# A change to a kernel

A Trainium2 kernel in raw Bass. Each change is traced through the code before it is run; then its result is given, and at the end why.

## The inputs

From the reference program:

~~~python
D_MODEL = 1024
BATCH = 1
SEQ = 512
DEPTH = 1
HEAD_DIM = 64
A_HEADS = 8
A_WIDTH = A_HEADS * HEAD_DIM
DECAY_LORA = 64
ICLR_LORA = 64
GATE_LORA = 160
GN_EPS = 64e-5
B_HEADS = 8
B_WIDTH = B_HEADS * HEAD_DIM
MOBA_BLOCK = 256
MOBA_TOP_K = 3
MOBA_Q_CHUNK = 16
FFN_HIDDEN = ((8 * D_MODEL // 3 + 255) // 256) * 256
RMS_EPS = 1e-6
SHIFT_WIDTH = 3 * A_WIDTH + DECAY_LORA + ICLR_LORA + GATE_LORA
PROJ_WIDTH = SHIFT_WIDTH + 3 * B_WIDTH + 2 * D_MODEL
kernel_name = "hybrid_rwkv7_moba_gated_block"
_drawn_inputs = setup_inputs
def setup_inputs(seed: int = 0) -> dict:
    key = jax.random.key(seed)
    ks = jax.random.split(key, 22)
    L = DEPTH
    f32 = jnp.float32
    def nrm(k, shape, scale):
        return jax.random.normal(k, shape, f32) * scale
    return {
        "x": nrm(ks[0], (BATCH, SEQ, D_MODEL), 1.0),
        "norm_mix_g": 1.0 + nrm(ks[1], (L, D_MODEL), 0.02),
        "w_in": nrm(ks[2], (L, D_MODEL, PROJ_WIDTH), D_MODEL ** -0.5),
        "mu_shift": jax.random.uniform(ks[3], (L, SHIFT_WIDTH), f32),
        "w0": jax.random.uniform(ks[4], (L, A_WIDTH), f32, -6.0, 0.0),
        "w_decay_up": nrm(ks[5], (L, DECAY_LORA, A_WIDTH), 0.5 * DECAY_LORA ** -0.5),
        "a0": nrm(ks[6], (L, A_WIDTH), 0.5),
        "w_iclr_up": nrm(ks[7], (L, ICLR_LORA, A_WIDTH), ICLR_LORA ** -0.5),
        "w_gate_up": nrm(ks[8], (L, GATE_LORA, A_WIDTH), GATE_LORA ** -0.5),
        "k_k": 0.85 + nrm(ks[9], (L, A_WIDTH), 0.05),
        "k_a": 1.0 + nrm(ks[10], (L, A_WIDTH), 0.05),
        "r_k": nrm(ks[11], (L, A_HEADS, HEAD_DIM), 0.1),
        "ln_x_w": 1.0 + nrm(ks[12], (L, A_WIDTH), 0.02),
        "ln_x_b": nrm(ks[13], (L, A_WIDTH), 0.02),
        "w_up_a": nrm(ks[14], (L, A_WIDTH, D_MODEL), A_WIDTH ** -0.5),
        "w_up_b": nrm(ks[15], (L, B_WIDTH, D_MODEL), B_WIDTH ** -0.5),
        "w_o": nrm(ks[16], (L, D_MODEL, D_MODEL), D_MODEL ** -0.5),
        "norm_ffn_g": 1.0 + nrm(ks[17], (L, D_MODEL), 0.02),
        "w_ffn_in": nrm(ks[18], (L, D_MODEL, 2 * FFN_HIDDEN), D_MODEL ** -0.5),
        "w_ffn_out": nrm(ks[19], (L, FFN_HIDDEN, D_MODEL), FFN_HIDDEN ** -0.5),
        "norm_final_g": 1.0 + nrm(ks[20], (D_MODEL,), 0.02),
    }
def setup_inputs(seed=0):
    import zlib
    import numpy as np
    out = dict(_drawn_inputs(seed))
    spreads = {}
    factors = {'norm_mix_g': 3.801,
     'w_decay_up': 7.212,
     'k_k': 27.079,
     'k_a': 3.041,
     'ln_x_w': 61.998,
     'ln_x_b': 59.278,
     'norm_ffn_g': 11.659,
     'norm_final_g': 8.763}
    for name, (base, spread) in spreads.items():
        noise = np.random.default_rng([zlib.crc32(name.encode()), seed]).standard_normal(out[name].shape)
        drawn = base * np.exp(spread * noise) if base else spread * noise
        out[name] = __import__('jax').numpy.asarray(drawn.astype(out[name].dtype))
    for name, factor in factors.items():
        out[name] = (out[name] * factor).astype(out[name].dtype)
    return out
~~~

## The kernel

This version passes the check below. Parts that the changes do not touch are left out, as marked.

~~~python
from contextlib import ExitStack
import concourse.bass as bass
from concourse import mybir
F32 = mybir.dt.float32
F32R = mybir.dt.float32r
U32 = mybir.dt.uint32
ALU = mybir.AluOpType
ACT = mybir.ActivationFunctionType
AX = mybir.AxisListType
P = 128
D = 1024
T = 512
KD = D // P
TT = T // P
HD = 64
AW = 512
NP_ = AW // P
NH = AW // HD
# ... lines 19 to 61 left out
def build(nc, x, norm_mix_g, w_in, mu_shift, w0, w_decay_up, a0, w_iclr_up, w_gate_up, k_k, k_a, r_k,
# ... lines 63 to 67 left out
    with ExitStack() as ctx:
        at = [(nc.sbuf_base + 31) // 32 * 32]
# ... lines 70 to 79 left out
        PS = ctx.enter_context(nc.psum_tensor("PS", [P, 8, 512], F32))
# ... lines 81 to 91 left out
        at[0] = (at[0] + ROW - 1) // ROW * ROW
# ... lines 93 to 102 left out
        at[0] = base
        lmix = sb("lmix", [P, 3, 512])
        assert at[0] <= mixers
        at[0] = base
        stage = sb("stage", [P, 2, NP_, T])
        at[0] = mixers
# ... lines 109 to 113 left out
        at[0] = mixers
        MT_rb = sb("MT_rb", [P, NH, 2, P])
        LK_rk = sb("LK_rk", [P, NH, 2, P])
        v_at = at[0]
        at[0] = mixers
# ... lines 119 to 124 left out
        at[0] = gate_at
# ... lines 126 to 132 left out
        at[0] = lora_at
        V_tok = sb("V_tok", [P, AW])
# ... lines 135 to 138 left out
        kkE_R = sb("kkE_R", [P, NP_, TT, 2, P])
# ... lines 140 to 149 left out
        at[0] = base
        sq = sb("sq", [P, NP_, T])
        kk = sb("kk", [P, NP_, T])
        at[0] = scratch
        sg = sb("sg", [P, NP_, T])
        X = sb("X", [P, NP_, T])
        at[0] = scratch
        Mfull = sb("Mfull", [P, NP_, 2, TT, P])
        inverse_at = at[0]
        at[0] = scratch
        Tc = sb("Tc", [P, NP_, 2, TT, QB])
        TTc = sb("TTc", [P, NP_, 2, TT, QB])
        U_sb = sb("U_sb", [P, NH, HD])
        TmT = sb("TmT", [P, NH, P])
        S_sb = sb("S_sb", [P, NP_, HD])
        S_tmp = sb("S_tmp", [P, NP_, HD])
        assert at[0] <= inverse_at
        at[0] = inverse_at
# ... lines 168 to 170 left out
        at[0] = inverse_at
        PR = sb("PR", [P, 2, 4, P])
        G_sb = PR[:, 0].rearrange("p h (two d) -> p (h two) d", two=2)
# ... lines 174 to 181 left out
        at[0] = top
        V_b = sb("V_b", [P, TT, AW])
        at[0] = top
        aT = sb("aT", [P, NP_, T])
        at[0] = mixers
# ... lines 187 to 194 left out
        at[0] = B_tok_at
        alibi = sb("alibi", [P, 2, T])
        assert at[0] <= kkE_at
        at[0] = kkE_at
# ... lines 199 to 202 left out
        at[0] = mixed
# ... lines 204 to 208 left out
        at[0] = base
# ... lines 210 to 216 left out
        at[0] = mix_end
        gates = sb("gates", [P, KD, 2, T])
        assert at[0] <= top
        at[0] = base
        xn2 = sb("xn2", [P, TT, D])
        junk2 = sb("junk2", [P, D])
        at[0] = base
# ... lines 224 to 364 left out
        def cols(bank, shape, **k):
            return PS[:, bank, :].rearrange(shape, **k)
# ... lines 367 to 506 left out
        def _(pool):
# ... lines 508 to 546 left out
            def rows(p):
                if p == 0:
                    pool.wait_ge(gmid_ready, 1)
                pool.tensor_tensor(gg[:, p, 0:TT - 1], kkE_R[:, p, 0:TT - 1, 1, P - 1], gmid[:, p, 1:TT], ALU.mult)\
# ... lines 551 to 553 left out
                pool.tensor_tensor(kkE_R[:, p, :, 1, :], by_chunk(rkvT[:, p, :]), kkE_R[:, p, :, 1, :], ALU.mult)\
# ... lines 555 to 570 left out
            pool.memset(TmT[:], 0.0).then_inc(T_zeros, 1)
            pool.wait_ge(rk_ready, NP_)
            pool.memset(MT_rb[:, :, 1, :], 0.0)
            pool.memset(LK_rk[:], 0.0).then_inc(score_zeros, 1)
            def place_T(c):
# ... lines 576 to 584 left out
                for q in range(NQ):
# ... lines 586 to 589 left out
                    link(pool.tensor_copy(TmT[r, :, r].rearrange("i (b a) j -> i b a j", b=2),
# ... lines 591 to 639 left out
        def _(act):
# ... lines 641 to 705 left out
            def exps(p):
# ... lines 707 to 710 left out
                act.activation(kkE_R[:, p, :, 1, :], by_chunk(X[:, p, :]), ACT.Exp, scale=-CDEC)
                act.activation(Kt[:, p, :], X[:, p, :], ACT.Exp, scale=CDEC)
                act.activation(kkE_R[:, p, :, 0, :], by_chunk(sg[:, p, :]), ACT.Exp, scale=-CDEC).then_inc(E_ready, 1)
# ... lines 714 to 729 left out
            def tokens(c):
                for i, (dst, bank) in enumerate(((V_tok, 2), (B_tok, 3), (K_tok, 0))[0:3 if c < TT - 1 else 1]):
# ... lines 732 to 735 left out
                    act.activation(dst[:], PS[:, bank, :], ACT.Copy).then_inc(tok_ready, 1)
            def join_32(c, half):
# ... lines 738 to 742 left out
                act.activation(TmT[lo, :, hi], PS[lo, 6 + half, 256:512].rearrange("p (h c) -> p h c", c=QB),
                               ACT.Copy).then_inc(T_ready, 1)
            def join_64(c, half):
                act.wait_ge(zz_mm, 4 * c + 2 + half + 1)
                act.activation(TmT[0:HD, 4 * half:4 * half + 4, HD:P],
                               PS[0:HD, 6 + half, 0:256].rearrange("p (h d) -> p h d", d=HD), ACT.Copy)\
                   .then_inc(T_ready, 1)
            def minus_u(c):
                for half in range(2):
# ... lines 752 to 755 left out
                    act.activation(U_sb[:, 4 * half:4 * half + 4, :],
# ... lines 757 to 915 left out
        def _(dve):
# ... lines 917 to 992 left out
            def key_rows(p):
                dve.wait_ge(kk_ready, p + 1)
                dve.wait_ge(E_ready, p + 1)
                e = kkE_R[:, p, :, 0, :]
# ... lines 997 to 1017 left out
            def scores(c):
                if c == 0:
                    dve.wait_ge(score_zeros, 1)
                for q in range(8):
# ... lines 1022 to 1025 left out
                    dst = (MT_rb if q < 4 else LK_rk)[:, h:h + 2]
# ... lines 1027 to 1040 left out
            def state_g(c):
                for half in range(2):
                    dve.wait_ge(g_mm, 2 * c + half + 1)
                    dve.tensor_copy(G_sb[:, 4 * half:4 * half + 4, :],
# ... lines 1045 to 1048 left out
            def state(c):
# ... lines 1050 to 1052 left out
                if c:
                    link(dve.tensor_tensor(S_tmp[:], src, S_sb[:], ALU.add))
                    dve.wait_ge(y_mm, c + 1)
                    dve.tensor_tensor(S_sb[:], S_tmp[:], wide(gg[:, :, c], HD), ALU.mult).then_inc(S_ready, 1)
                else:
                    dve.tensor_tensor(S_sb[:], src, wide(gg[:, :, c], HD), ALU.mult).then_inc(S_ready, 1)
# ... lines 1059 to 1252 left out
        def _(pe):
            def three(out_, a_hi, a_lo, b_hi, b_lo, start, stop):
                pe.matmul(out_, a_hi, b_hi, start=start, stop=False)
                pe.matmul(out_, a_hi, b_lo, start=False, stop=False)
                return pe.matmul(out_, a_lo, b_hi, start=False, stop=stop)
            def project(u, fourth, bank, width=P, act_=(hT_hi, hT_lo), k0=0, nk=KD, fresh=None):
                q = fourth % NSPL
                for k in range(nk):
# ... lines 1261 to 1263 left out
                    ins = three(PS[0:width, bank, :], w_hi[:, q, w], w_lo[:, q, w], act_[0][:, k, :],
# ... lines 1265 to 1299 left out
            def key_products(p):
# ... lines 1301 to 1309 left out
                for c in range(TT):
                    for odd in range(2):
                        r = slice(HD * odd, HD * odd + HD)
                        ins = pe.matmul(PS[:, b + odd, c * P:(c + 1) * P], kkE_R[r, p, c, 0, :],
# ... lines 1314 to 1316 left out
            def scores(c):
# ... lines 1318 to 1329 left out
                for q in range(0, 8, 2):
                    bank_free(q)
                    bank_free(q + 1)
                    for i in range(2):
                        for odd in range(2):
                            r = slice(HD * odd, HD * odd + HD)
                            p = 2 * (q % 4 // 2) + i
                            ins = pe.matmul(PS[:, (q + odd) % 4, i * 2 * P:(i + 1) * 2 * P],
                                            (Bt if q < 4 else Kt)[r, p, cs],
                                            kkE_R[r, p, c, :, :].rearrange("p a b -> p (a b)"),
                                            start=True, stop=True)
                            if i == 1:
                                ins.then_inc(score_mm, 1)
                    if c:
                        fill(c, 0, 2 + q // 2, 1)
            def tokens(c):
                cs = slice(c * P, (c + 1) * P)
                for i, (bank, sd) in enumerate(((2, 7), (3, 8), (0, 5))[0:3 if c < TT - 1 else 1]):
                    pe.wait_ge(score_ready, 8 * c + sd)
                    for p in range(NP_):
                        src = (rkvT[:, 8 + p, cs], Bt[:, p, cs], Kt[:, p, cs])[i]
                        ins = pe.transpose(PS[:, bank, p * P:(p + 1) * P], src, ident[:])
                    ins.then_inc(tok_mm, 1)
            def products_32(c, half):
                lo, hi = slice(HD * half, HD * half + QB), slice(HD * half + QB, HD * half + HD)
                if half == 0:
                    pe.wait_ge(score_ready, 8 * c + 4)
                    if c == 0:
                        pe.wait_ge(t_loaded, 16 * NQ)
                        pe.wait_ge(TTc_ready, 1)
                        pe.wait_ge(vb_ready, TT)
                        pe.wait_ge(bonv_ready, NP_)
                    else:
                        pe.wait_ge(yc_ready, c)
                if c:
                    pe.wait_ge(G_ready, 2 * (c - 1) + half + 1)
                for h in range(NH):
                    ins = pe.matmul(PS[hi, 4 + half, QB * h:QB * h + QB], MT_rb[lo, h, 0, hi], Tc[lo, h % 4, h // 4, c, :],
                                    start=True, stop=True, tile_position=(HD * half, HD * half + QB))
                ins.then_inc(pr_mm, 1)
            def products_64(c, half):
                pe.wait_ge(T_ready, 4 * c + 2)
                for i in range(4):
                    h = 4 * half + i
                    ins = pe.matmul(PS[HD:P, 4 + half, i * HD:i * HD + HD], MT_rb[0:HD, h, 0, HD:P], Tm[0:HD, h, :],
                                    start=True, stop=True)
                ins.then_inc(pr_mm, 1)
            def merge_32(c, half):
                lo, hi = slice(HD * half, HD * half + QB), slice(HD * half + QB, HD * half + HD)
                pe.wait_ge(pr_ready, 4 * c + half + 1)
                if c:
                    pe.wait_ge(U_ready, 2 * (c - 1) + half + 1)
                else:
                    pe.wait_ge(m_odd_ready, NP_)
                if half:
                    pe.wait_ge(fill_ready, 2 * c + 1)
                for h in range(NH):
                    w = PR[hi, h // 4, h % 4, 0:QB]
                    tt = TTc[hi, h % 4, h // 4, c, :]
                    if half == 0:
                        pe.matmul(PS[hi, 6, QB * h:QB * h + QB], tt, w, start=True, stop=True,
                                  tile_position=(QB, QB))
                    ins = pe.matmul(PS[lo, 6 + half, 256 + QB * h:256 + QB * h + QB], w, tt,
                                    start=True, stop=True, tile_position=(HD * half + QB, HD * half))
                ins.then_inc(zz_mm, 1)
            def merge_64(c, half):
                pe.wait_ge(pr_ready, 4 * c + 2 + half + 1)
                pe.wait_ge(T_ready, 4 * c + 2)
                for i in range(4):
                    ins = pe.matmul(PS[0:HD, 6 + half, i * HD:(i + 1) * HD], PR[HD:P, half, i, 0:HD],
                                    TmT[HD:P, 4 * half + i, HD:P], start=True, stop=True)
                ins.then_inc(zz_mm, 1)
            def fill(c, i, k0, nk):
                u = U_QK + 2 * c + i
                q = u % NSPL
                for k in range(k0, k0 + nk):
                    if k == 0:
                        take(u)
                        if i == 0 and c == 0:
                            pe.wait_ge(vb_ready, 1)
                        if i and c < TT - 1:
                            pe.wait_ge(tok_ready, 3 * c + 2)
                        elif i:
                            pe.wait_ge(score_ready, 8 * c + 8)
                    w = slice(k * P, (k + 1) * P)
                    ins = three(PS[:, FILL_BANK[i], :], w_hi[:, q, w], w_lo[:, q, w], hT_hi[:, k, :], hT_lo[:, k, :], k == 0,
# ... lines 1416 to 1421 stand in the diff
                if c:
                    pe.wait_ge(S_ready, c)
                pe.wait_ge(pr_ready, 4 * (c + 1))
# ... lines 1425 to 1440 stand in the diff
                for half in range(2):
                    pe.wait_ge(G_ready, 2 * c + half + 1)
# ... lines 1443 to 1450 stand in the diff
                for h in range(NH):
                    r = slice(HD * (h % 2), HD * (h % 2) + HD)
                    hc = slice(h * HD, (h + 1) * HD)
                    o = PS[r, 0, (h // 2) * HD:(h // 2 + 1) * HD]
                    pe.matmul(o, K_tok[:, hc], V_tok[:, hc], start=True, stop=False)
                    ins = pe.matmul(o, B_tok[:, hc], U_sb[:, 4 * (h % 2) + h // 2, :], start=False, stop=True)
                ins.then_inc(s_mm, 1)
            def outputs(c):
                pe.wait_ge(U_ready, 2 * c + 2)
                pe.wait_ge(G_ready, 2 * c + 2)
                for odd, bank in ((0, 4), (1, 5)):
# ... lines 1462 to 1475 stand in the diff
                if c + 1 < TT:
                    pe.wait_ge(score_ready, 8 * (c + 1) + 8)
                for p in range(NP_):
                    ins = pe.transpose(PS[:, 1, p * P:(p + 1) * P],
                                       yT[:, p, :], ident[:])
                ins.then_inc(yT_mm, 1)
            for u in range(N_SHIFT):
                take(u)
                if u >= 3:
                    pe.wait_ge(mixed_ready, u - 1)
                project(u, u, shift_bank(u), GH if u in (U_LORA + 1, U_LORA + 2) else P, fresh=0 if u == 0 else None)\
                    .then_inc(w_used, 1)
                if u in (3, 4):
                    lora(2 * (u - 3))
                    lora(2 * (u - 3) + 1)
                if 4 <= u < 8:
                    key_norm(u - 4)
                if u in (9, 11):
                    key_products(u - 9)
                    key_products(u - 8)
            def gate_rows():
                for p in range(NP_):
                    if p == NP_ - 1:
                        pe.wait_ge(mixed_ready, N_SHIFT)
                    for k in range(2):
                        ins = pe.matmul(PS[:, 1 + p, :], wupg[:, k, p * P:(p + 1) * P], gdT[:, k, :],
                                        start=k == 0, stop=k == 1)
                ins.then_inc(gate_mm, 1)
            def bonus_rows(p):
                pe.wait_ge(rk_ready, p + 1)
                pe.wait_ge(gate_ready, p + 1)
                pe.matmul(PS[:, 1 + p, :], blk1[:], rk[:, p, :], start=True, stop=True).then_inc(bonus_mm, 1)
            for j in range(4):
                u = U_VB + j
                q = u % NSPL
                take(u)
                if j == 0:
                    pe.wait_ge(nrm2_ready, NP_)
                    pe.wait_ge(mixed_ready, N_SHIFT - 1)
                    pe.wait_ge(m_even_ready, NP_)
                    pe.wait_ge(m_odd_ready, NP_)
                for kk_ in range(2):
                    k = 2 * j + kk_
                    w = slice(512 * kk_, 512 * kk_ + 512)
                    for t in range(TT):
                        ts = slice(t * P, (t + 1) * P)
                        ins = three(PS[:, VB_BANK[t], :], hT_hi[:, k, ts], hT_lo[:, k, ts], w_hi[:, q, w], w_lo[:, q, w],
                                    k == 0, k == KD - 1)
                ins.then_inc(w_used, 1)
                if j == 0:
                    gate_rows()
                if j == 2:
                    for p in range(NP_):
                        bonus_rows(p)
            for c in range(TT):
                more = c + 1 < TT
                scores(c)
                tokens(c)
                fill(c, 0, 6, 2)
                if c:
                    y_T(c - 1)
                products_32(c, 0)
                fill(c, 1, 0, 1)
                products_32(c, 1)
                fill(c, 1, 1, 1)
                merge_32(c, 0)
                merge_32(c, 1)
                fill(c, 1, 2, 1)
                products_64(c, 0)
                products_64(c, 1)
                fill(c, 1, 3, 1)
                merge_64(c, 0)
                merge_64(c, 1)
                solve(c)
                fill(c, 1, 5, 2)
                if more:
                    state(c)
                fill(c, 1, 7, 1)
                outputs(c)
            def attn_scores(m):
# ... lines 1556 to 1703 left out
~~~

## The check

Each version is built for the chip and then run in the instruction-level simulator with its race detector on. The run must end, and the outputs must be finite and agree with the reference within bounds. A version can fail by a data race, a semaphore race, a deadlock, NaN or inf, wrong values, a read of memory that it has not written, or a refusal by the build. The simulator fills memory that was never written with NaN and refuses most reads of bytes that still belong to an earlier tile. The race detector takes semaphore waits and drains, with what follows from them, as order. Queue order serves between TensorE's matmuls and transposes, except in the row-tile case below; on another engine it does not order a compute instruction's write after an earlier compute instruction's read, whatever the distance. It also counts as data races, when nothing orders them, two engines on one PSUM bank and 32-partition quadrant, reads included; two matmuls from different row tiles of one tiling mode into one bank and quadrant; and two Pool instructions in which different Q7 cores both read or both write the same 16 partitions, the cores being counted from each operand's start partition. A wait on an engine's compute instruction covers its earlier compute instructions. Most reads of SBUF or PSUM bytes last written under another tensor's name are refused, padding included.

## Change 1, to the kernel above

~~~diff
--- before.py
+++ after.py
@@ -1416,6 +1416,12 @@
                                 k == KD - 1)
                 if k == KD - 1:
                     ins.then_inc(w_used, 1)
+            def lower(out_, lhs, rhs, start, stop):
+                pe.matmul(out_[0:HD], lhs[0:HD, 0:HD], rhs[0:HD], start=start, stop=stop)
+                return pe.matmul(out_[HD:P], lhs[:, HD:P], rhs, start=start, stop=stop)
+            def from_state(out_, lhs, rhs, stop):
+                pe.matmul(out_[0:HD], lhs[:, 0:HD], rhs, start=False, stop=stop)
+                return pe.matmul(out_[HD:P], lhs[:, HD:P], rhs, start=False, stop=stop)
             def solve(c):
                 pe.wait_ge(tok_ready, 3 * c + (3 if c < TT - 1 else 1))
                 pe.wait_ge(score_ready, 8 * c + 8)
@@ -1425,16 +1431,16 @@
                 for odd in range(2):
                     for i in range(4):
                         h = 2 * i + odd
-                        ins = pe.matmul(PS[:, 4 + odd, i * HD:(i + 1) * HD], LK_rk[:, 4 * odd + i, 0, :],
-                                        V_tok[:, h * HD:(h + 1) * HD], start=i == 0 or c == 0, stop=c == 0)
+                        ins = lower(PS[:, 4 + odd, i * HD:(i + 1) * HD], LK_rk[:, 4 * odd + i, 0, :],
+                                    V_tok[:, h * HD:(h + 1) * HD], start=i == 0 or c == 0, stop=c == 0)
                     if c == 0:
                         ins.then_inc(g_mm, 1)
                 if c:
                     for i in range(4):
                         for odd in range(2):
                             r = slice(HD * odd, HD * odd + HD)
-                            ins = pe.matmul(PS[:, 4 + odd, i * HD:(i + 1) * HD], kkE_R[r, i, c, 0, :], S_sb[r, i, :],
-                                            start=False, stop=i == 3)
+                            ins = from_state(PS[:, 4 + odd, i * HD:(i + 1) * HD], kkE_R[r, i, c, 0, :], S_sb[r, i, :],
+                                             stop=i == 3)
                             if i == 3:
                                 ins.then_inc(g_mm, 1)
                 fill(c, 1, 4, 1)
@@ -1443,8 +1449,8 @@
                     pe.wait_ge(T_ready, 4 * (c + 1))
                     for i in range(4):
                         h = 4 * half + i
-                        ins = pe.matmul(PS[:, 6 + half, i * HD:(i + 1) * HD], TmT[:, h, :], G_sb[:, h, :],
-                                        start=True, stop=True)
+                        ins = lower(PS[:, 6 + half, i * HD:(i + 1) * HD], TmT[:, h, :], G_sb[:, h, :],
+                                    start=True, stop=True)
                     ins.then_inc(u_mm, 1)
             def state(c):
                 pe.wait_ge(U_ready, 2 * c + 2)
@@ -1462,14 +1468,14 @@
                     for i in range(4):
                         h, sh = 2 * i + odd, 4 * odd + i
                         o = PS[:, bank, i * HD:(i + 1) * HD]
-                        pe.matmul(o, LK_rk[:, sh, 1, :], V_tok[:, h * HD:(h + 1) * HD], start=i == 0, stop=False)
-                        ins = pe.matmul(o, MT_rb[:, sh, 1, :], U_sb[:, sh, :], start=False, stop=c == 0 and i == 3)
+                        lower(o, LK_rk[:, sh, 1, :], V_tok[:, h * HD:(h + 1) * HD], start=i == 0, stop=False)
+                        ins = lower(o, MT_rb[:, sh, 1, :], U_sb[:, sh, :], start=False, stop=c == 0 and i == 3)
                 if c:
                     for i in range(4):
                         for odd, bank in ((0, 4), (1, 5)):
                             r = slice(HD * odd, HD * odd + HD)
-                            ins = pe.matmul(PS[:, bank, i * HD:(i + 1) * HD], kkE_R[r, i, c, 1, :], S_sb[r, i, :],
-                                            start=False, stop=i == 3)
+                            ins = from_state(PS[:, bank, i * HD:(i + 1) * HD], kkE_R[r, i, c, 1, :], S_sb[r, i, :],
+                                             stop=i == 3)
                 ins.then_inc(y_mm, 1)
             def y_T(c):
                 pe.wait_ge(yn_ready, c + 1)
~~~

### Trace

1. The diff, hunk by hunk.
- Hunk 1 adds `lower` (a matmul onto `out_[0:HD]` with K=64 rows, M=64, then one onto `out_[HD:P]` with the full `rhs`, K=128, M=64) and `from_state` (two M=64 matmuls over the same K rows).
- Hunk 2, `solve`: `LK_rk[..., 0, :]` times `V_tok` goes through `lower`, the `kkE_R`/`S_sb` product through `from_state`; banks 4 and 5, `g_mm`.
- Hunk 3, `solve`: `TmT` times `G_sb` goes through `lower`; banks 6 and 7, `u_mm`.
- Hunk 4, `outputs`: `LK_rk[..., 1, :]`, `MT_rb[..., 1, :]` through `lower`, the state product through `from_state`; banks 4 and 5, `y_mm`.

2. Shapes and legality. In `lower`, `lhs` is [128,128] and `rhs` [128,64]. First matmul: lhsT [64,64] from partition 0, rhs [64,64] from partition 0, output partitions 0-63: tile (0,0), 64x64. Second: `lhs[:, HD:P]` [128,64], rhs [128,64], output partitions 64-127: row 0, column 64, size 128x64. The printed `state` already issues K=128, M=64 onto `PS[r, 0, ...]` with `r` at 64, and `products_64` issues K=64, M=64 onto `PS[HD:P, ...]`. The Trainium skill ("TensorE: Matmul & The Clock Gate") says the row tile follows the operands' start partition and the column tile the output's start partition, at 0/32/64/96. All starts here are 0 or 64. In `from_state` with odd=1, `kkE_R[r, ...]` and `S_sb[r, ...]` both start at 64, outputs at 0 and 64: tiles (64,0) and (64,64). Operands are SBUF, outputs fp32 PSUM, 64 columns. Legal.

3. Is the dropped block zero? `lower` omits `lhs[64:128, 0:64]` times `rhs[64:128]`, that is source index 64-127 feeding output index 0-63.
- `TmT`: `pool.memset(TmT[:], 0.0)`; `place_T` writes diagonal blocks `TmT[r, :, r]`; `join_32` writes `TmT[lo, :, hi]`; `join_64` writes `TmT[0:HD, ..., HD:P]`. The definitions of `r`, `lo`, `hi` on those engines are left out; the printed writes are on or above the diagonal, so `TmT[64:128, :, 0:64]` keeps its zeros. The block that is needed, `TmT[0:64, h, 64:128]`, is inside `lhs[:, HD:P]`. Exact.
- `LK_rk`, `MT_rb`: PE `scores` uses `Bt`/`Kt[r, p, cs]` as lhsT and `kkE_R` as rhs, so partitions hold the source token and columns the destination token. Source 64-127 into destination 0-63 is anti-causal. `pool.memset(MT_rb[:, :, 1, :], 0.0)` and `pool.memset(LK_rk[:], 0.0)` zero exactly the three operands passed to `lower`. `MT_rb[..., 0, :]`, which is not zeroed, is not passed. The DVE masking lines are left out. A causal recurrence that passes needs this block to contribute zero, so the omission matches.

4. Written-bits in `solve`, banks 4 and 5. The Trainium skill ("PSUM — Partial Sum Buffer") says a first matmul clears bits over the bank only on the quadrants it writes, and one without the flag overwrites where the bit is clear and adds where set.
- c=0: `start=i == 0 or c == 0` is true for every i; each half overwrites its 64 columns; nothing accumulates later. Correct.
- c=1, odd=0, i=0: first matmul clears bank 4 quadrants 0-1, writes columns 0-63; second clears quadrants 2-3 only, so the bits just set on quadrants 0-1 survive. i=1..3: start false, bits clear on columns 64-255 in all four quadrants, overwrite and set. Bank 5 the same.
- `from_state`, i=0..3: both halves find bits set and add. c=2 and c=3 repeat this, each opening with i=0 clearing both halves.
Both halves get their own clearing matmul, so no stale bits from `products_32`/`products_64` remain.

5. Hunk 3: `start=True, stop=True` on both halves for every h, overwrite only. Columns 0-255 of banks 6 and 7, all 128 partitions, are written as before.

6. `outputs`, c=0, odd=0, i=0: `LK_rk` lower with start clears both halves and writes columns 0-63; `MT_rb` lower adds on both. i=1: overwrite then add on columns 64-127; likewise up to 255. For c=1..3 `from_state` adds on top. The sums equal the old ones.

7. Row-tile conflicts. The check counts two matmuls from different row tiles of one tiling mode into one bank and quadrant. The 64x64 mode is newly used on banks 4-7, so each neighbour is listed.
- Inside `lower`: the halves go to different quadrants and differ in mode.
- Bank 4: `lower` first half is row 0; `from_state` odd=0 is row 0; `products_64(c,0)` is row 0. One row tile throughout.
- Banks 6, 7: `merge_64` is 64x64 with `PR[HD:P, ...]`, row 64, into `PS[0:HD, 6 + half, 0:256]`; the new first half is row 0 into the same quadrants. Is it ordered? `pe.wait_ge(T_ready, 4 * (c + 1))` stands before it; the fourth `T_ready` increment of chunk c comes from `join_64(c, 1)`, which waits on `zz_mm` for `merge_64`. For c=0 the value 4, for c=3 the value 16. Closed by a semaphore chain. The next `merge_64(c+1)` follows `pe.wait_ge(U_ready, 2 * c + 2)`.
- Bank 5, quadrants 2-3: `products_64(c,1)` (row 0) then `from_state` odd=1 (row 64). `pe.wait_ge(pr_ready, 4 * (c + 1))` in `solve` closes it. Forward, `products_32(c+1)` waits `yc_ready`.

8. Bank 5, quadrants 0-1, c=1. In `solve`, odd=1 issues `lower(PS[:, 5, ...])`, whose first matmul is K=64, M=64, row tile 0, onto partitions 0-63, for i=0..3. Directly after, `if c:` runs `from_state(PS[:, 4 + odd, ...], kkE_R[r, i, c, 0, :], S_sb[r, i, :])` with odd=1, `r` = 64:128; its first matmul is K=64, M=64, row tile 64, onto partitions 0-63 of bank 5. Same mode, same bank, same quadrants, even the same columns, different row tiles. Between them the printed lines hold no wait: `g_mm` is incremented there only `if c == 0`, and `S_ready` and `pr_ready` are waited on before both. Before the change the pair was 128x128 against 64x128, two modes, with a single row tile per bank in the 64-row mode (odd=0 in bank 4, odd=1 in bank 5). The Trainium skill ("PSUM — Partial Sum Buffer") states that row tiles of one tiling mode writing one bank and quadrant collide and need software synchronisation. Queue order does not serve across row tiles. This is an unordered pair, first at c=1, again at c=2 and c=3.

9. `outputs`, c≥1, `(1, 5)`: the first halves of both `lower` calls are row 0 on bank 5 quadrants 0-1, followed without a wait by `from_state` odd=1 at row 64. The same conflict, later in the queue.

10. Semaphores. Each increment moves to the second matmul of its helper; counts are unchanged (`g_mm` 2, `u_mm` 2, `y_mm` 1 per chunk), and a wait on it covers the earlier half. No new waits, no new space, no new reads outside the old operands.

11. Weighing. The build should accept the operands, chunk 0 should run clean, and the arithmetic is equivalent. The conflict of step 8 is structural and present on every schedule: bank 5, partitions 0-63, row tile 0 against row tile 64 in the 64x64 mode, in `solve(1)`. The forecast is a data race reported there. The remaining doubt is how the detector classes tiling modes.

Verdict before the run: it fails with a data race (chance of passing: 10 in 100).

### Result

The version failed with a data race.

~~~text
PsumBankConflict: PSUM bank conflict (core 0): PE WRITE(PS) and the earlier PE WRITE(PS) both use PSUM bank 5, partitions 0-31, and nothing orders them: the earlier instruction is PE instruction #896 and engine PE is only synchronized with PE instructions through #870. PSUM collision: two Tensor Engine matmuls from different row tiles (stationary operands at SBUF partitions 0 and 64, tiling mode 64x64) write the same PSUM bank quadrant (partitions 0-63 and 0-63) without ordering. The PE array runs different row tiles of one tiling mode concurrently; on trn2 this is NRT error 1004 (PSUM_COLLISION) at 4 or more fp32 columns per matmul and silently wrong sums at 1-2 columns.
Prior Instruction I-3886 :  PE Matmult out=[dt.float32@PS_set+2752:[[4096, 64], [1, 64]]] in=[dt.float32@V_tok_81_set+448:[[512, 64], [1, 64]], dt.float32@LK_rk_72_set+1792:[[2048, 64], [1, 64]]] start_tensor_calc=False stop_tensor_calc=False tile_size=(64, 64) tile_position=(0, 0) 
Current Instruction I-3890 :  PE Matmult out=[dt.float32@PS_set+2560:[[4096, 64], [1, 64]]] in=[dt.float32@S_sb_102_set+16384:[[256, 64], [1, 64]], dt.float32@kkE_R_84_set+262400:[[4096, 64], [1, 64]]] start_tensor_calc=False stop_tensor_calc=False tile_size=(64, 64) tile_position=(64, 0) 
~~~

## Trying a fix

Step 8 holds. I-3886 is `lower`'s first half at PS offset 2752, bank 5 column 192, so i=3; I-3890 is `from_state`'s first half at 2560, i=0. The repair must leave one row tile in 64x64 mode; `from_state` skips nothing by splitting.

~~~diff
--- before.py
+++ after.py
@@ -1421,6 +1421,5 @@
                 return pe.matmul(out_[HD:P], lhs[:, HD:P], rhs, start=start, stop=stop)
             def from_state(out_, lhs, rhs, stop):
-                pe.matmul(out_[0:HD], lhs[:, 0:HD], rhs, start=False, stop=stop)
-                return pe.matmul(out_[HD:P], lhs[:, HD:P], rhs, start=False, stop=stop)
+                return pe.matmul(out_, lhs, rhs, start=False, stop=stop)
             def solve(c):
                 pe.wait_ge(tok_ready, 3 * c + (3 if c < TT - 1 else 1))
~~~

Each state product becomes one 64x128 matmul, as before the change, in `solve` and `outputs` alike. Bank 5 then meets row 64 only in 64x128 mode and row 0 in 64x64 mode. The clearing matmuls still cover all four quadrants, sums and semaphore counts stay, and `lower` still skips the zero block. The remaining doubts are whether the detector separates these two modes, and left-out masks or later matmuls. Chance of passing: 88 in 100.

The patched version passed the check.

The check passes, so the race is gone; the patch cures it and covers `outputs` through the same helper, giving up only the split of the state products. It was not run on a chip. "must leave one row tile" is too strong: a semaphore wait would also serve. "row 64 only in 64x128 mode" is false: `products_32(c, 1)` writes bank 5 from rows 64-95 at `tile_position=(64, 96)`.

## Why change 1 failed

The message gives the rule: TensorE runs different row tiles of one tiling mode concurrently, so queue order does not order their writes to one PSUM bank and quadrant. The Trainium skill ("PSUM — Partial Sum Buffer") agrees. Before the change these lines were protected by their modes, 128x128 against 64x128. By message and skill page, different row tiles of one tiling mode that run concurrently raise error 1004 on trn2 at 4 or more fp32 columns per matmul.

The trace in hindsight. Step 8 decided it, and the message confirms its bank, quadrants and row tiles. One clause of step 7 is false: the 64x64 mode is not "newly used on banks 4-7", since the printed `products_64` (banks 4 and 5) and `merge_64` (banks 6 and 7) already had 64 rows and 64 columns before the change. What is new is that mode in `solve` and `outputs`. The forecast does not rest on that clause.

The doubt in step 11 is settled: the message names "tiling mode 64x64" for both matmuls, and the patched version passes with 64x64 at row 0 beside 64x128 at row 64. Step 3 rested on left-out masking lines; the patched version still drops the block and its outputs agree with the reference within bounds. Step 7 rested on left-out lines behind `pr_ready` and `yc_ready`; in the patched version the state product in bank 5 is 64x128 and `products_64` is 64x64, so its pass does not test that order between row tiles. The failing run did not reach the pair in step 9, and the patched version no longer has it.

To carry over. When a change alters a matmul's K, M or start partitions, recompute its tiling mode and row tile, then list the other matmuls of that mode that write the same PSUM bank and quadrant. A pair from different row tiles needs a wait or an explicit drain between the two, operands that start at one partition (one row tile), shapes that put the two in different modes, or outputs in different banks or quadrants, because TensorE queue order does not cover it.
